# A change to a kernel

A Trainium2 kernel in raw Bass. Each change is traced through the code before it is run; then its result is given, and at the end why.

## The inputs

From the reference program:

~~~python
D_MODEL = 1024
BATCH = 1
SEQ = 2048
DEPTH = 1
DEC_BATCH = 8
DEC_SEQ = 16
PAST_LEN = 128
CHUNK = 64
D_CONV = 512
CONV_WIDTH = 31
D_SG = 512
SG_HEADS = 4
SG_HEAD_DIM = D_SG // SG_HEADS
SG_CHUNK = 128
D_MIX = D_CONV + D_SG
N_MEM = 256
X_HEADS = 4
X_HEAD_DIM = D_MODEL // X_HEADS
N_GROUPS = 4
EXPERTS_PER_GROUP = 8
N_EXPERTS = N_GROUPS * EXPERTS_PER_GROUP
TOP_K = 2
D_EXPERT = 512
MOE_BLOCK = 128
EPS = 1e-6
kernel_name = "hybrid_conv_sgmlp_memxattn_hmoe_stream_step"
~~~

The reference program's inputs, by name, type and shape:

~~~text
x_prompt: float32 [1, 2048, 1024]
x_sample: float32 [8, 16, 1024]
mem_prompt: float32 [1, 256, 1024]
state_conv: float32 [1, 8, 30, 512]
cache_mem_k: float32 [1, 8, 256, 4, 256]
cache_mem_v: float32 [1, 8, 256, 4, 256]
g_mix: float32 [1, 1024]
w_in: float32 [1, 1024, 2048]
conv_w: float32 [1, 31, 512]
conv_b: float32 [1, 512]
ln_conv_g: float32 [1, 512]
ln_conv_b: float32 [1, 512]
ln_v_g: float32 [1, 512]
ln_v_b: float32 [1, 512]
w_sg: float32 [1, 4, 128, 128]
b_sg: float32 [1, 4, 128]
w_out: float32 [1, 1024, 1024]
g_mem: float32 [1, 1024]
w_mk: float32 [1, 1024, 1024]
w_mv: float32 [1, 1024, 1024]
g_xattn: float32 [1, 1024]
w_xq: float32 [1, 1024, 1024]
w_xo: float32 [1, 1024, 1024]
g_ffn: float32 [1, 1024]
w_router_group: float32 [1, 1024, 4]
b_router_group: float32 [1, 4]
w_router_expert: float32 [1, 4, 1024, 8]
b_router_expert: float32 [1, 4, 8]
w_expert_gate: float32 [1, 32, 1024, 512]
w_expert_up: float32 [1, 32, 1024, 512]
w_expert_down: float32 [1, 32, 512, 1024]
g_final: float32 [1024]
~~~

## The kernel

This version passes the check below. Parts that the changes do not touch are left out, as marked.

~~~python
from contextlib import ExitStack, contextmanager
import numpy as np
import concourse.bass as bass
from concourse import mybir
F32 = mybir.dt.float32
I32 = mybir.dt.int32
U32 = mybir.dt.uint32
ALU = mybir.AluOpType
ACT = mybir.ActivationFunctionType
X = mybir.AxisListType.X
P = 128
D = 1024
KD = D // P
NT = 17
PT = 16
SEQS, SLEN = 8, 16
DC = 512
CG = DC // P
TAPS = 31
# ... lines 20 to 23 left out
NG, EPG, NE = 4, 8, 32
DE = 512
KE = DE // P
TOK = NT * P
# ... lines 28 to 30 left out
HALF = P // LANES
EPL = NE // LANES
REG = CAP + P
EARLY = 11
STEPS_MIN = PAIRS // P
LAST = 4
QUAD = 32
QUADS = P // QUAD
# ... lines 39 to 41 left out
EXPERT_COLS = 3 * 4096
# ... lines 43 to 48 left out
        self.v, self.half, self.par = v, half, par
    def at(self, k):
        par = (self.par + k) % 2
        return Tile(self.v + k, self.half + (self.par + k - par) // 2, par)
    def exists(self, n=NT):
        return not isinstance(self.v, int) or 0 <= self.v < n
def fixed(v):
    return Tile(v, v // 2, v % 2)
def need(eng, sem, value):
    if isinstance(value, int) and value <= 0:
        return
    eng.wait_ge(sem, value)
# ... lines 61 to 69 left out
def build(nc, I, O):
# ... lines 71 to 86 left out
    with top:
        def alloc(stack):
            def sb(name, shape, dt=F32):
                return stack.enter_context(nc.sbuf_tensor(name, shape, dt))
# ... lines 91 to 98 left out
        sb, _, sem = alloc(top)
# ... lines 100 to 102 left out
        h3_d = nc.dram_tensor("h3_scratch", [TOK + P, D], F32, kind="Internal").ap()
# ... lines 104 to 107 left out
        ident = sb("ident", [P, P])
# ... lines 109 to 129 left out
        def settle(eng):
            eng.sem_inc(settled[eng], 1)
# ... lines 132 to 160 left out
        def load_split(sp, dst, src, signal, width=D):
# ... lines 162 to 166 left out
        def turn_split(dve, dst, src):
            return dve.transpose(dst.rearrange("p k (b r) -> p b k r", r=QUAD), src.rearrange("p (b a k) -> p b k a", b=QUADS, a=QUAD))
        def row(dram, t):
            return dram[bass.ds(t.v, 1), :, :].rearrange("a p d -> (a p) d")
        with one_stage() as st:
# ... lines 172 to 177 left out
            hT = [spare[1 + i].rearrange("p (k n) -> p k n", k=KD) for i in range(2)]
# ... lines 179 to 217 left out
            pst = pb("a_pst", [P, 4, P])
            psx = pb("a_psx", [P, CG, P])
# ... lines 220 to 235 left out
            with nc.Block() as block:
# ... lines 237 to 551 left out
                def _(dve):
                    def conv(pair_half, first, taps):
                        base = pair_half * (4 * TAPS) + first * TAPS
# ... lines 555 to 571 left out
                    def conv_sample(taps):
                        base = (PT // 2) * 4 * TAPS
# ... lines 574 to 713 left out
                def _(pe):
                    def turn_first():
                        pe.wait_ge(S["normed"], 1)
                        for k in range(KD):
                            last = pe.transpose((pst if k < 4 else psy)[:, k % 4, :], xn[:].rearrange("p (j k) -> p k j", k=KD)[:, k, :], ident[:])
                            if k % 4 == 3:
                                last.then_inc(S["turned"], 1)
                    def turn_x(t, half):
                        pe.wait_ge(S["normed"], t.v + 1)
                        if t.v == 1 and half == 0:
                            pe.wait_ge(S["first_half"], 1)
                        need(pe, S["hT_done"], 2 * t.v + half)
                        for j in range(4):
                            k = 4 * half + j
                            last = pe.transpose(pst[:, j, :], xn[:].rearrange("p (j k) -> p k j", k=KD)[:, k, :], ident[:])
                        last.then_inc(S["turned"], 1)
# ... lines 730 to 898 left out
        with one_stage() as st:
# ... lines 900 to 906 left out
            pst = [pb(f"q_pst{i}", [P, 8, P]) for i in range(2)]
# ... lines 908 to 910 left out
            with nc.Block() as block:
# ... lines 912 to 954 left out
                def _(dve):
# ... lines 956 to 967 left out
                    dve.tensor_copy(qT[:], pst[1][:]).then_inc(S["t_done"], 1)
# ... lines 969 to 1041 left out
        with one_stage() as st:
# ... lines 1043 to 1058 left out
            S = {n: sem("s_" + n) for n in ("zeroed q_only ka_psum kb_psum ka_done kb_done s_psum o_psum o_done oT_psum max_done nb_done "
                                            "exp_done rc_done prob_done pT_psum pT_done oT_done h2T_done").split()}
            x1n_here = [sem(f"s_x1n_here{i}") for i in range(2)]
            with nc.Block() as block:
                @block.sync
                def _(sp):
# ... lines 1065 to 1072 left out
                    sp.wait_ge(S["s_psum"], 2)
                    for i in range(4, SEQS):
                        load_cache(sp, "cache_mem_v", i, late[i % 4], value_here[i])
                    sp.wait_ge(x1n_here[0], 16 * QUADS)
# ... lines 1077 to 1086 left out
                def _(act):
# ... lines 1088 to 1091 left out
                    for i in range(SEQS):
                        act.wait_ge(S["ka_psum"], i + 1)
                        if i >= 4:
                            act.wait_ge(S["s_psum"], 1)
                        act.activation(KTs[i % 4][:, :, 0:P], psa[:], ACT.Copy).then_inc(S["ka_done"], 1)
# ... lines 1097 to 1104 left out
                    act.activation(o_tok[:, 0:512], pso[:, 0:512], ACT.Copy).then_inc(S["o_done"], 1)
                    act.wait_ge(S["oT_psum"], 1)
                    act.activation(qT[:], psa[:], ACT.Copy).then_inc(S["oT_done"], 1)
                @block.vector
                def _(dve):
                    dve.wait_ge(S["zeroed"], 1)
                    spread(dve.tensor_copy, qT[:], 1, "q_only")
                    for i in range(SEQS):
                        if i == 1:
                            dve.wait_ge(x1n_here[1], 16 * QUADS)
                            turn_split(dve, h2T[1][:], x1n[1][:]).then_inc(S["h2T_done"], 1)
                        dve.wait_ge(S["kb_psum"], i + 1)
                        if i >= 4:
                            dve.wait_ge(S["s_psum"], 1)
                        dve.tensor_copy(KTs[i % 4][:, :, P:2 * P], psb[:]).then_inc(S["kb_done"], 1)
                    dve.wait_ge(S["s_psum"], 2)
                    dve.tensor_reduce(mx[:], pss[:], X, ALU.max).then_inc(S["max_done"], 1)
                    dve.wait_ge(S["max_done"], 1)
                    dve.tensor_scalar(nb[:], mx[:], -SCALE, None, ALU.mult).then_inc(S["nb_done"], 1)
# ... lines 1124 to 1126 left out
                    dve.tensor_tensor(prob[:], prob[:], rc[:].unsqueeze(2).to_broadcast([P, HEADS, NMEM]), ALU.mult).then_inc(S["prob_done"], 1)
# ... lines 1128 to 1132 left out
                def _(pe):
# ... lines 1134 to 1143 left out
                    def scores(u):
# ... lines 1145 to 1152 left out
                        last.then_inc(S["s_psum"], 1)
# ... lines 1154 to 1191 left out
                    for c in range(8):
                        last = pe.transpose(psa[:, c, :], o_tok[:, P * c:P * c + P], ident[:])
                    last.then_inc(S["oT_psum"], 1)
                    next_scores(12, 4)
        def load_part(eng, e, base, n, r):
            name, k, here = (("w_expert_gate", KD, gate_here), ("w_expert_up", KD, up_here), ("w_expert_down", KE, down_here))[n]
            need(eng, here, 16 * r)
            if not isinstance(r, int):
# ... lines 1200 to 1206 stand in the diff
            x2 = [sb(f"r_x2{i}", [P, D]) for i in range(2)]
            h3 = [sb(f"r_h3{i}", [P, D]) for i in range(2)]
            h3T = sb("r_h3T", [P, KD, P])
            h3s = sb("r_h3s", [P, D])
            gf = sb("r_gffn", [P, D])
# ... lines 1212 to 1254 left out
            pst = pb("r_pst", [P, KD, P])
            pss = pss_r
            psx = pb("r_psx", [P, D])
# ... lines 1258 to 1277 left out
            steps_row = sb("p_steps_row", [1, 4, NS], I32)
            loads_row = sb("p_loads_row", [1, 3, NE], I32)
            count = sb("p_count", [1, 1], I32)
            most = sb("p_most", [1, 1])
# ... lines 1282 to 1288 stand in the diff
            sg = x1r[1][:, 0:DE]
            hb = x1r[1][:, DE:2 * DE]
            hT = x1r[0][:, 0:KE * P].rearrange("p (k n) -> p k n", k=KE)
# ... lines 1292 to 1299 left out
            oidx = [sb(f"f_oidx{i}", [P, 1], I32) for i in range(2)]
            sidx = sb("f_sidx", [P, 1], I32)
# ... lines 1302 to 1306 left out
            psh = psr[:].rearrange("p (j n) -> p j n", j=4)
            psh_hi = psu[:, 256:512].rearrange("p (j n) -> p j n", j=2)
            ups = [psu[:, 0:256], psk[:, 0:256]]
            names = ("consts iotas squares1 eps1 rstd1 h2T_done s_psum max_done nb_done exp_done rc_done prob_done "
# ... lines 1311 to 1316 left out
            x2_out = [sem(f"r_x2_out{i}") for i in range(2)]
            h3_out = [sem(f"r_h3_out{i}") for i in range(2)]
            probs_here = sem("r_probs_here")
# ... lines 1320 to 1326 stand in the diff
            xr_here = [sem(f"f_xr_here{i}") for i in range(2)]
            out_out = [sem(f"f_out_out{i}") for i in range(2)]
            pair_here = [sem(f"e_pair_here{i}") for i in range(2)]
            spair_here = [sem(f"e_spair_here{i}") for i in range(2)]
            x_here = [sem(f"e_x_here{i}") for i in range(2)]
            y_out = [sem(f"e_y_out{i}") for i in range(2)]
            def count_pairs(eng):
                eng.wait_ge(T["count_known"], 1)
                return eng.value_load(count[0:1, 0:1], min_val=(STEPS_MIN + 1 - LAST) // 2, max_val=(STEPS_MAX + 1 - LAST) // 2)
            def expert_steps(eng, pairs, work):
                for t in range(1, 4):
                    work(fixed(t))
# ... lines 1339 to 1349 left out
            with nc.Block() as block:
                @block.sync
                def _(sp):
# ... lines 1353 to 1361 left out
                    def store_h3(i):
                        sp.wait_ge(S["h3_done"], i + 1)
                        sp.dma_start(h3_d[P * i + P:P * i + 2 * P, :], h3[i % 2][:]).then_inc(h3_out[i % 2], 16)
# ... lines 1365 to 1378 left out
                    for s in range(NT + 1):
# ... lines 1380 to 1392 left out
                        if s == NT - 1:
                            sp.wait_ge(S["s_psum"], NT - 1)
# ... lines 1395 to 1399 left out
                    sp.wait_ge(S["p_turned"], 1)
                    sp.wait_ge(S["prob_out"], 16 * (NT - 2))
                    for n in range(2):
# ... lines 1403 to 1409 stand in the diff
                    with sp.Fori(0, NE - 3) as g:
                        r = g + 3
                        free = sp.value_load(loads_row[0:1, 0, bass.ds(r, 1)], min_val=1, max_val=STEPS_MAX + 1)
                        e = sp.value_load(loads_row[0:1, 1, bass.ds(r, 1)], min_val=0, max_val=NE - 1)
                        base = sp.value_load(loads_row[0:1, 2, bass.ds(r, 1)], min_val=0, max_val=2 * EXPERT_COLS)
                        sp.wait_ge(T["gate_done"], free)
                        settle(sp)
                        load_part(sp, e, base, 0, r)
                        sp.wait_ge(T["up_done"], free)
                        settle(sp)
                        load_part(sp, e, base, 1, r)
                        sp.wait_ge(T["down_done"], free)
                        settle(sp)
                        load_part(sp, e, base, 2, r)
                    pairs = count_pairs(sp)
                    for i in range(2):
                        sp.wait_ge(y_out[i], 16 * (pairs + 2 - i))
# ... lines 1427 to 1432 left out
                    for here in (gate_here, up_here, down_here):
                        sp.wait_ge(here, 16 * NE)
                @block.gpsimd
                def _(pool):
                    pool.iota(iota4[:], [[1, NG]], base=0, channel_multiplier=0, allow_small_or_imprecise_dtypes=True).then_inc(S["iotas"], 1)
                    pool.iota(iota32[:], [[1, NE]], base=0, channel_multiplier=0, allow_small_or_imprecise_dtypes=True).then_inc(S["iotas"], 1)
                    pool.affine_select(out=lower[:], in_=ones[:], compare_op=ALU.is_gt, fill=0.0, base=0,
                                       pattern=[[1, P]], channel_multiplier=-1).then_inc(S["iotas"], 1)
                    pool.iota(tokens_f[:], [[P, NT], [0, 2]], base=P, channel_multiplier=1, allow_small_or_imprecise_dtypes=True).then_inc(S["iotas"], 1)
                    pool.iota(bidx[:], [[0, 1]], base=0, channel_multiplier=1, allow_small_or_imprecise_dtypes=True).then_inc(S["lists"], 1)
                    for lane in range(LANES):
                        pool.iota(first_row[:, lane:lane + 1], [[0, 1]], base=EPL * REG * lane, channel_multiplier=HALF, allow_small_or_imprecise_dtypes=True).then_inc(S["lists"], 1)
                        pool.memset(last_row[:, lane:lane + 1], float(EPL * REG * (lane + 1) - HALF)).then_inc(S["lists"], 1)
                    pool.memset(zero[:], 0.0).then_inc(S["lists"], 1)
                    pool.iota(prio[:, 0:2], [[HALF + 1, 2]], base=HALF - P, channel_multiplier=0, allow_small_or_imprecise_dtypes=True).then_inc(S["lists"], 1)
                    pool.iota(prio[:, 2:EPL], [[1, EPL - 2]], base=4 * HALF - P + 2, channel_multiplier=0, allow_small_or_imprecise_dtypes=True).then_inc(S["lists"], 1)
                    pool.memset(prio[:, EPL:EPL + 1], float(EPL - P)).then_inc(S["lists"], 1)
                    pool.iota(prio[:, EPL + 1:NE], [[1, EPL - 1]], base=3 * HALF - P + EPL + 1, channel_multiplier=0, allow_small_or_imprecise_dtypes=True).then_inc(S["lists"], 1)
                    pool.memset(load[:, 1, 0:1], 1.0).then_inc(S["lists"], 1)
                    pool.iota(load[:, 2, :], [[1, NE]], base=0, channel_multiplier=0, allow_small_or_imprecise_dtypes=True).then_inc(S["lists"], 1)
                    pool.iota(load[:, 3, 0:EPL], [[0, EPL // 2], [EXPERT_COLS, 2]], base=EXPERT_COLS, channel_multiplier=0, allow_small_or_imprecise_dtypes=True).then_inc(S["lists"], 1)
                    pool.memset(load[:, 3, EPL:NE], 0.0).then_inc(S["lists"], 1)
                    pool.iota(slot_base[:], [[0, EPL // 2], [EXPERT_COLS, 2]], base=EXPERT_COLS, channel_multiplier=0).then_inc(S["lists"], 1)
                    pool.iota(place_f[:, 0, :], [[0, 2]], base=PT * P, channel_multiplier=1, allow_small_or_imprecise_dtypes=True).then_inc(S["iotas"], 1)
                    pool.iota(place_f[:, 1:NT, :], [[P, PT], [0, 2]], base=0, channel_multiplier=1, allow_small_or_imprecise_dtypes=True).then_inc(S["iotas"], 1)
                    def rms1(i):
                        pool.wait_ge(S["squares1"], i)
                        need(pool, S["exp_done"], i - 1)
                        settle(pool)
                        pool.tensor_scalar(rs1[:, 0:1], ss1[:], EPS, SCALE ** -2, ALU.add, ALU.mult).then_inc(S["eps1"], 1)
# ... lines 1463 to 1471 left out
                    def scatter_slots(i):
                        pool.wait_ge(S["slot"], i + 1)
                        for k in range(2):
                            settle(pool)
                            pool.indirect_dma_start(out=table_d, out_offset=bass.IndirectOffsetOnAxis(ap=slot_i[i % 2][:, k:k + 1], axis=0),
                                                    in_=val[i % 2][:, k, :], in_offset=None).then_inc(scattered[i % 2], 16)
                    def fetch_pairs(t, dst, here):
                        for lane in range(LANES):
                            base = pool.value_load(steps_row[0:1, lane, bass.ds(t.v, 1)], min_val=0, max_val=NE * REG - HALF)
                            pool.dma_start(dst[HALF * lane:HALF * lane + HALF, :], table_d[bass.ds(base, HALF), :]).then_inc(here, 16)
                    def fetch(t):
                        need(pool, T["token_done"], t.v - 1)
                        settle(pool)
                        fetch_pairs(t, pair[t.par], pair_here[t.par])
                    def fetch_again(t):
                        need(pool, F["added"], 2 * t.v - 2)
                        settle(pool)
# ... lines 1489 to 1499 stand in the diff
                        settle(pool)
                        pool.indirect_dma_start(out=yb[t.par][:], out_offset=None, in_=x2_d.rearrange("t p d -> (t p) d"),
                                                in_offset=bass.IndirectOffsetOnAxis(ap=stoken[t.par][:], axis=0)).then_inc(xr_here[t.par], 16)
                    def scatter_x(t):
                        pool.wait_ge(F["added"], 2 * t.v + 2)
                        settle(pool)
                        pool.indirect_dma_start(out=x2_d.rearrange("t p d -> (t p) d"),
                                                out_offset=bass.IndirectOffsetOnAxis(ap=stoken[t.par][:], axis=0),
                                                in_=yb[t.par][:], in_offset=None).then_inc(y_out[t.par], 16)
# ... lines 1509 to 1512 left out
                    def scatter_out(t):
# ... lines 1514 to 1516 left out
                        pool.indirect_dma_start(out=O["y_p"].rearrange("b t d -> (b t) d"),
                                                out_offset=bass.IndirectOffsetOnAxis(ap=oidx[t.par][:], axis=0),
                                                in_=zb[t.par][:], in_offset=None, bounds_check=PT * P - 1, oob_is_err=False).then_inc(out_out[t.par], 16)
                    def early():
                        for i in range(2):
                            pool.wait_ge(scattered[i], 32 * ((EARLY + 2 - i) // 2))
                            pool.wait_ge(h3_out[i], 16 * ((EARLY + 2 - i) // 2))
                        for dst, here in ((pair[0], pair_here[0]), (spair[0], spair_here[0])):
                            for lane in range(LANES):
                                pool.dma_start(dst[HALF * lane:HALF * lane + HALF, :],
                                               table_d[EPL * REG * lane:EPL * REG * lane + HALF, :]).then_inc(here, 16)
# ... lines 1528 to 1555 left out
                    rstd(fixed(0))
                    scatter_out(fixed(0))
                    pairs = count_pairs(pool)
                    def work(t, j=-LAST):
                        gather_x(t)
                        if j < LAST - 2:
                            gather(t.at(2))
                        if j < LAST - 3:
                            fetch(t.at(3))
                        if j < LAST - 1:
                            fetch_again(t.at(1))
                            if j == 1:
                                pool.drain()
                            scatter_x(t)
                        else:
# ... lines 1571 to 1577 stand in the diff
                                pool.wait_ge(out_out[i], 16 * (pairs + LAST // 2 - i))
                                settle(pool)
                            pool.wait_ge(F["oidx"], 2 * (pairs + LAST // 2))
                            settle(pool)
# ... lines 1582 to 1584 left out
                        if j < LAST - 1:
                            scatter_out(t)
                    expert_steps(pool, pairs, work)
                    pool.wait_ge(F["ending_scaled"], 1)
                    pool.indirect_dma_start(out=O["y_s"].rearrange("b t d -> (b t) d"),
                                            out_offset=bass.IndirectOffsetOnAxis(ap=sidx[:], axis=0),
                                            in_=zb[1][:], in_offset=None, bounds_check=P - 1, oob_is_err=False).then_inc(F["ending_rows"], 16)
                    pool.indirect_dma_start(out=O["y_p"].rearrange("b t d -> (b t) d"),
                                            out_offset=bass.IndirectOffsetOnAxis(ap=oidx[1][:], axis=0),
                                            in_=zb[1][:], in_offset=None, bounds_check=PT * P - 1, oob_is_err=False).then_inc(F["ending_rows"], 16)
                    pool.wait_ge(F["ending_rows"], 32)
                @block.scalar
                def _(act):
                    act.dma_start(gf[:], I["g_ffn"].partition_broadcast(P).rearrange("p a d -> p (a d)")).then_inc(S["consts"], 16)
                    def square1(i):
# ... lines 1600 to 1602 left out
                        act.activation(pst[:].rearrange("p k n -> p (k n)"), x1r[i % 2][:], ACT.Square, scale=1 / 32, accum_out=ss1[:]).then_inc(S["squares1"], 1)
                    def pT_out(i):
                        act.wait_ge(S["p_turned"], 1)
                        need(act, S["o_psum"], i)
                        act.activation(pT, pst[:], ACT.Copy).then_inc(S["pT_last"], 1)
                    def h3T_out(i):
                        act.wait_ge(S["turned"], i - (NT - 3))
                        need(act, S["r_psum"], i)
                        act.activation(h3T[:], pst[:], ACT.Copy).then_inc(S["h3T_last"], 1)
# ... lines 1612 to 1644 left out
                    def silu(t):
                        act.wait_ge(T["gate_done"], t.v + 2)
                        need(act, T["h_done"], 2 * t.v)
                        act.activation(sg[:], psg[:], ACT.Silu).then_inc(T["silu_done"], 1)
# ... lines 1649 to 1668 stand in the diff
                            need(act, F["squares"], 2 * t.v + m)
                            if m == 0:
                                need(act, F["summed"], t.v)
                            if not isinstance(t.v, int):
# ... lines 1673 to 1689 stand in the diff
                        squares(t)
                    expert_steps(act, pairs, work)
                @block.vector
                def _(dve):
# ... lines 1694 to 1699 left out
                    def h2T_out(i):
                        need(dve, x1n_here[i % 2], 16 * QUADS * ((i - 1) // 2))
                        need(dve, S["s_psum"], i - 2)
                        turn_split(dve, h2T[i % 2][:], x1n[i % 2][:]).then_inc(S["h2T_done"], 1)
                    def pT_out(i):
                        dve.wait_ge(probs_here, 16 * QUADS * i)
                        need(dve, S["o_psum"], i)
                        turn_split(dve, pT, probs).then_inc(S["pT_done"], 1)
                    def h3T_out(i):
                        dve.wait_ge(h3s_here, 16 * QUADS * (i + 1))
                        need(dve, S["r_psum"], i)
                        turn_split(dve, h3T[:], h3s[:]).then_inc(S["h3T_done"], 1)
                    def softmax(i):
                        dve.wait_ge(S["s_psum"], i)
# ... lines 1714 to 1718 left out
                        dve.tensor_scalar(nb[:], mx[:], rs1[:, 1:2], -1.0, ALU.mult, ALU.mult).then_inc(S["nb_done"], 1)
# ... lines 1720 to 1723 left out
                        dve.tensor_tensor(prob[:], prob[:], rc[:].unsqueeze(2).to_broadcast([P, HEADS, NMEM]), ALU.mult).then_inc(S["prob_done"], 1)
                    def add_x2(i):
# ... lines 1726 to 1728 left out
                        dve.tensor_tensor(x2[i % 2][:], psx[:], x1r[i % 2][:], ALU.add).then_inc(S["x2_done"], 1)
                    def make_h3(i):
                        dve.wait_ge(S["rstd"], i + 1)
                        need(dve, h3_out[i % 2], 16 * (i // 2))
                        dve.scalar_tensor_tensor(out=h3[i % 2][:], in0=x2[i % 2][:], scalar=rs[:, 1:2], in1=gf[:],
                                                 op0=ALU.mult, op1=ALU.mult).then_inc(S["h3_done"], 1)
# ... lines 1735 to 1781 left out
                    def place(i):
# ... lines 1783 to 1798 left out
                        put(dve.scalar_tensor_tensor(out=val[par][:, :, 2], in0=sooner_f[par][:], scalar=NOWHERE, in1=place_f[:, i, :], op0=ALU.mult, op1=ALU.add), "rank2")
# ... lines 1800 to 1805 left out
                        ins.then_inc(T["link"], 1)
                        dve.wait_ge(T["link"], n[0])
                    def lanes(ap):
# ... lines 1809 to 1820 stand in the diff
                        for m in range(2):
                            if m == 0 and not (isinstance(t.v, int) and t.v == 0):
                                dve.wait_ge(T["up_half"], t.v)
                            else:
                                dve.wait_ge(T["up_done"], t.v + 2)
                            c = slice(256 * m, 256 * m + 256)
                            up = psu[:, c] if isinstance(t.v, int) and t.v == 0 else ups[m]
                            dve.tensor_tensor(hb[:, c], up, sg[:, c], ALU.mult).then_inc(T["h_done"], 1)
                    def hT_out(t):
                        dve.wait_ge(T["h_turned"], 2 * t.v + 2)
                        dve.wait_ge(T["down_done"], t.v + 1)
                        dve.tensor_copy(hT[:, 2:4, :], psh_hi).then_inc(T["hT_hi"], 1)
                    def rows(t):
# ... lines 1834 to 1836 left out
                        dve.tensor_copy(stoken[t.par][:], spair[t.par][:, 0:1]).then_inc(T["stoken_done"], 1)
                        dve.tensor_copy(oidx[t.par][:], spair[t.par][:, 2:3]).then_inc(F["oidx"], 1)
                    def add_x(t):
                        dve.wait_ge(xr_here[t.par], 16 * (t.half + 1))
                        for m in range(2):
                            dve.wait_ge(T["down_done"] if m else T["y_half"], t.v + 1 + m)
                            c = slice(512 * m, 512 * m + 512)
                            dve.scalar_tensor_tensor(out=yb[t.par][:, c], in0=psx[:, c], scalar=spair[t.par][:, 1:2], in1=yb[t.par][:, c],
                                                     op0=ALU.mult, op1=ALU.add).then_inc(F["added"], 1)
                    def scale(t, done="scaled"):
# ... lines 1847 to 1850 left out
                        dve.scalar_tensor_tensor(out=zb[t.par][:], in0=yb[t.par][:], scalar=frs[:, t.par:t.par + 1], in1=gl[:],
                                                 op0=ALU.mult, op1=ALU.mult).then_inc(F[done], 1)
                    def pad_early():
                        dve.wait_ge(S["pad_psum"], 1)
                        dve.tensor_scalar(pad[:], psk[0:1, 64:64 + NE].rearrange("p (l e) -> p l e", l=LANES)[:, :, 0], float(HALF), float(HALF),
                                          ALU.min, ALU.subtract).then_inc(S["pad_size"], 1)
                        dve.wait_ge(S["pad_size"], 1)
# ... lines 1858 to 1866 stand in the diff
                        if 1 <= s - 1 < NT - 1:
                            pT_out(s - 1)
                        if 0 <= s - 2 < NT - 2:
                            h3T_out(s - 2)
                        if s == EARLY + 4:
                            pad_early()
                            tokens(fixed(0))
                            rows(fixed(0))
# ... lines 1875 to 1922 left out
                    dve.tensor_scalar(tab[:, 2:3], passed[:, 0, 0:1], float(EPL - 1), None, ALU.min).then_inc(T["listed"], 1)
                    dve.tensor_scalar(tab[:, 3:4], wanted[:], 16.0, None, ALU.mult).then_inc(T["listed"], 1)
# ... lines 1925 to 1936 left out
                    dve.wait_ge(S["s_psum"], NT - 1)
# ... lines 1938 to 1943 left out
                    pairs = count_pairs(dve)
# ... lines 1945 to 1949 left out
                    def scale_sample():
# ... lines 1951 to 1953 left out
                        dve.scalar_tensor_tensor(out=sample, in0=sample, scalar=frs[:, 2:3], in1=gl[:],
                                                 op0=ALU.mult, op1=ALU.mult).then_inc(F["sample_done"], 1)
                    def work(t, j=-LAST):
# ... lines 1957 to 1959 left out
                        if j == LAST - 1:
# ... lines 1961 to 1963 left out
                        if j < LAST - 1:
                            xT_out(t.at(1))
# ... lines 1966 to 1968 left out
                        scale(t, "scaled" if j < LAST - 1 else "ending_scaled")
                    expert_steps(dve, pairs, work)
                @block.tensor
# ... lines 1972 to 1978 stand in the diff
                    def scores(i, n):
                        if n == 0:
                            need(pe, S["h2T_done"], i - 1)
# ... lines 1982 to 1985 left out
                        if n == 1:
                            last.then_inc(S["s_psum"], 1)
                    def turn_h3(i):
                        pe.wait_ge(S["h3_done"], i + 1)
                        pe.wait_ge(S["pT_last" if i == NT - 2 else "h3T_last"], 1)
                        for k in range(KD):
                            last = pe.transpose(pst[:, k, :], h3[i % 2][:].rearrange("p (j k) -> p k j", k=KD)[:, k, :], ident[:])
# ... lines 1993 to 2014 left out
                    def ranks(i):
# ... lines 2016 to 2018 left out
                        need(pe, S["total_done"], i)
                        need(pe, S["rk"], i)
                        if i > EARLY:
# ... lines 2022 to 2035 stand in the diff
                        return pe.value_load(slot_base[0:1, bass.ds(e, 1)], min_val=EXPERT_COLS, max_val=2 * EXPERT_COLS), wanted
                    def both(out, xt, base, at, start, stop, n=512):
                        pe.matmul(out[0:HALF, :], xt[:, 0:HALF], W[:, bass.ds(base + at, n)], start=start, stop=stop)
                        return pe.matmul(out[HALF:P, :], xt[:, HALF:P], W[:, at:at + n], start=start, stop=stop)
# ... lines 2040 to 2046 stand in the diff
                        last.then_inc(T["h_turned"], 1)
# ... lines 2048 to 2054 stand in the diff
                        last.then_inc(T["gate_done"], 1)
                        pe.wait_ge(up_here, wanted)
                        need(pe, T["h_done"], 2 * t.v)
                        for m in range(2):
                            if m and isinstance(t.v, int) and t.v == 1:
                                pe.wait_ge(T["loads_known"], 1)
                            for k in range(KD):
# ... lines 2062 to 2080 stand in the diff
                    def gate_early(ks):
# ... lines 2082 to 2087 stand in the diff
                            last.then_inc(T["gate_done"], 1)
                    def up_early(ks):
                        if ks[0] == 0:
                            pe.wait_ge(up_here, 32)
                        for k in ks:
                            last = product(psu, k, 4096 + 512 * k, k == KD - 1)
                        if ks[-1] == KD - 1:
                            last.then_inc(T["up_done"], 1)
                    def turn_h_early():
                        pe.wait_ge(S["lg_done"], 2 * NT)
                        for m in range(2):
                            pe.wait_ge(T["h_done"], m + 1)
                            for k in (2 * m, 2 * m + 1):
                                last = pe.transpose(psh[:, k, :], hb[:, P * k:P * k + P], ident[:])
                            last.then_inc(T["h_turned"], 1)
                    def down_early():
                        pe.wait_ge(down_here, 32)
                        pe.wait_ge(S["x2_done"], NT)
                        pe.wait_ge(T["hT_lo"], 1)
                        pe.wait_ge(T["hT_hi"], 1)
                        for n in range(2):
# ... lines 2109 to 2113 left out
                            last.then_inc(T["down_done" if n else "y_half"], 1)
                    def turn_plan(m):
                        pe.wait_ge(T["listed"], 2 * m + 1)
                        for j in range(2):
                            last = pe.transpose(psp[0:1, 2 * m + j, :], tab[:, 2 * m + j:2 * m + j + 1], ident[:])
                        last.then_inc(T["turned"], 1)
                    pe.sem_inc(S["s_psum"], 1)
                    pe.sem_inc(T["gate_done"], 1)
                    pe.sem_inc(T["up_done"], 1)
                    pe.sem_inc(T["down_done"], 1)
                    for s in range(NT):
                        if s == EARLY + 4:
                            pe.wait_ge(S["total_done"], EARLY + 1)
                            pe.wait_ge(S["rk"], EARLY + 1)
# ... lines 2128 to 2137 stand in the diff
                        if 0 <= s - 1 < NT:
                            residual(s - 1, 0)
                            residual(s - 1, 1)
# ... lines 2141 to 2166 left out
                    for j in range(3):
                        last = pe.matmul(psk[0:1, NE * j:NE * j + NE], cols[:, j + 1:j + 2], at_place[:], start=True, stop=True)
                    last.then_inc(T["sorted"], 1)
# ... lines 2170 to 2177 stand in the diff
_INS = ["x_prompt", "x_sample", "mem_prompt", "state_conv", "cache_mem_k", "cache_mem_v", "g_mix", "w_in", "conv_w", "conv_b",
        "ln_conv_g", "ln_conv_b", "ln_v_g", "ln_v_b", "w_sg", "b_sg", "w_out", "g_mem", "w_mk", "w_mv", "g_xattn", "w_xq",
        "w_xo", "g_ffn", "w_router_group", "b_router_group", "w_router_expert", "b_router_expert", "w_expert_gate",
        "w_expert_up", "w_expert_down", "g_final"]
_OUTS = {"y_p": (1, 2048, D), "y_s": (SEQS, SLEN, D), "state_p": (HIST, DC), "state_s": (SEQS, HIST, DC),
         "k": (NMEM, D), "v": (NMEM, D), "sgv": (P, DC)}
def kernel(**inputs):
# ... lines 2185 to 2187 left out
    arrays, I, O = {}, {}, {}
    for name in _INS:
        a = np.ascontiguousarray(inputs[name])
        arrays[f"in_{name}"] = a
        I[name] = nc.dram_tensor(f"in_{name}", a.shape, mybir.dt.from_np(a.dtype), kind="ExternalInput").ap()
    for name, shape in _OUTS.items():
        O[name] = nc.dram_tensor(f"out_{name}", shape, F32, kind="ExternalOutput").ap()
# ... lines 2195 to 2199 left out
~~~

## The check

Each version is built for the chip and then run in the instruction-level simulator with its race detector on. The run must end, and the outputs must be finite and agree with the reference within bounds. A version can fail by a data race, a semaphore race, a deadlock, NaN or inf, wrong values, a read of memory that it has not written, or a refusal by the build. The simulator fills memory that was never written with NaN and refuses most reads of bytes that still belong to an earlier tile. The race detector takes semaphore waits and drains, with what follows from them, as order. Queue order serves between TensorE's matmuls and transposes, except in the row-tile case below; on another engine it does not order a compute instruction's write after an earlier compute instruction's read, whatever the distance. It also counts as data races, when nothing orders them, two engines on one PSUM bank and 32-partition quadrant, reads included; two matmuls from different row tiles of one tiling mode into one bank and quadrant; and two Pool instructions in which different Q7 cores both read or both write the same 16 partitions, the cores being counted from each operand's start partition. A wait on an engine's compute instruction covers its earlier compute instructions. Most reads of SBUF or PSUM bytes last written under another tensor's name are refused, padding included.

## Change 1, to the kernel above

~~~diff
--- before.py
+++ after.py
@@ -1200,7 +1200,7 @@
                 settle(eng)
             dst = W[:, base + 4096 * n:base + 4096 * n + 4096] if isinstance(base, int) else W[:, bass.ds(base + 4096 * n, 4096)]
             eng.dma_start(dst.rearrange("p (k n) -> p k n", k=k),
-                          I[name][0][bass.ds(e, 1), :, :].rearrange("a (k p) n -> p (a k) n", p=P)).then_inc(here, 16)
+                          I[name][0][bass.ds(e, 1), :, :].rearrange("a (k p) n -> p (a k) n" if n == 2 else "a (p k) n -> p (a k) n", p=P)).then_inc(here, 16)
         with one_stage() as st:
             sb, pb, sem = alloc(st)
             x1r = [sb(f"r_x1r{i}", [P, D]) for i in range(2)]
@@ -1282,7 +1282,7 @@
             most_i = sb("p_most_i", [1, 1], I32)
             pair = [sb(f"e_pair{i}", [P, 3]) for i in range(2)]
             spair = [sb(f"e_spair{i}", [P, 3]) for i in range(2)]
-            token = [sb(f"e_token{i}", [P, 1], I32) for i in range(2)]
+            token = [sb(f"e_token{i}", [P, QUADS], I32) for i in range(2)]
             stoken = [sb(f"e_stoken{i}", [P, 1], I32) for i in range(2)]
             xg = x1n
             xT = [h2T[1], h2T[0]]
@@ -1320,7 +1320,7 @@
             h3s_here = sem("r_h3s_here")
             scattered = [sem(f"r_scattered{i}") for i in range(2)]
             e_names = ("counted listed turned placed sorted link steps_known slots_known loads_known count_known "
-                     "token_done stoken_done x_turned xT_done gate_done up_half up_done down_done y_half silu_done h_done h_turned "
+                     "token_done stoken_done first_here first_turned first_lo xT_done gate_done up_half up_done down_done y_half silu_done h_done h_turned "
                      "hT_lo hT_hi").split()
             T = {n: sem("e_" + n) for n in e_names}
             F = {n: sem("f_" + n) for n in "gl_here squares summed rstd scaled oidx added sidx sample_here sample_square sample_sum sample_rstd sample_done sample_out ending_rows ending_scaled".split()}
@@ -1403,7 +1403,7 @@
                         load_part(sp, 1, 2 * EXPERT_COLS, n, 2)
                     sp.wait_ge(S["h3_done"], NT)
                     sp.dma_start(gl[:], I["g_final"].rearrange("(a d) -> a d", a=1).partition_broadcast(P).rearrange("p a d -> p (a d)")).then_inc(F["gl_here"], 16)
-                    sp.wait_ge(x_here[1], 16)
+                    sp.wait_ge(T["first_here"], 16)
                     for n in (2,):
                         load_part(sp, 1, 2 * EXPERT_COLS, n, 2)
                     sp.wait_ge(T["loads_known"], 1)
@@ -1489,11 +1489,18 @@
                         fetch_pairs(t, spair[t.par], spair_here[t.par])
                     def gather(t):
                         pool.wait_ge(T["token_done"], t.v + 1)
-                        need(pool, T["x_turned"], 2 * (t.v - 1))
+                        need(pool, T["xT_done"], t.v - 1)
                         settle(pool)
-                        pool.indirect_dma_start(out=xg[t.par][:], out_offset=None,
-                                                in_=h3_d[0:P * (EARLY + 2), :] if isinstance(t.v, int) and t.v == 0 else h3_d,
-                                                in_offset=bass.IndirectOffsetOnAxis(ap=token[t.par][:], axis=0)).then_inc(x_here[t.par], 16)
+                        if isinstance(t.v, int) and t.v == 1:
+                            pool.indirect_dma_start(out=xg[1][:], out_offset=None, in_=h3_d,
+                                                    in_offset=bass.IndirectOffsetOnAxis(ap=token[1][:, 0:1], axis=0)).then_inc(T["first_here"], 16)
+                            return
+                        h3_rows = h3_d[0:P * (EARLY + 2), :] if isinstance(t.v, int) and t.v == 0 else h3_d
+                        for b in range(QUADS):
+                            c = D // QUADS
+                            pool.indirect_dma_start(out=xg[t.par][:, c * b:c * b + c], out_offset=None,
+                                                    in_=h3_rows.rearrange("t (q c) -> (t q) c", q=QUADS),
+                                                    in_offset=bass.IndirectOffsetOnAxis(ap=token[t.par][:, b:b + 1], axis=0)).then_inc(x_here[t.par], 16)
                     def gather_x(t):
                         pool.wait_ge(T["stoken_done"], t.v + 1)
                         need(pool, y_out[1 - t.par], 16 * (t.half + t.par))
@@ -1571,7 +1578,7 @@
                             pool.wait_ge(F["sample_sum"], 1)
                             pool.tensor_tensor(frs[:, 2:3], fsum[:, 2:3], mhalf[:], ALU.pow).then_inc(F["sample_rstd"], 1)
                             for i in range(2):
-                                pool.wait_ge(x_here[i], 16 * (pairs + LAST // 2))
+                                pool.wait_ge(x_here[i], 16 * QUADS * (pairs + LAST // 2 - i))
                                 settle(pool)
                                 pool.wait_ge(pair_here[i], 32 * (pairs + LAST // 2))
                                 settle(pool)
@@ -1649,20 +1656,15 @@
                     def hT_out(t):
                         act.wait_ge(T["h_turned"], 2 * t.v + 1)
                         act.wait_ge(T["down_done"], t.v + 1)
-                        act.activation(hT[:, 0:2, :], psh[:, 0:2, :], ACT.Copy).then_inc(T["hT_lo"], 1)
-                    def xT_out(t):
-                        act.wait_ge(T["x_turned"], 2 * t.v + 1)
-                        need(act, T["up_done"], t.v)
-                        act.activation(xT[t.par][:, 0:4, :], pst[:, 0:4, :], ACT.Copy).then_inc(T["xT_done"], 1)
+                        for k in range(2):
+                            act.activation(hT[:, k, :], psh[:, k, :], ACT.Copy).then_inc(T["hT_lo"], 1)
                     gate_exps(NT - 1)
                     act.wait_ge(S["x2_done"], NT - 1)
                     silu(fixed(0))
                     act.wait_ge(S["x2_done"], NT)
                     act.wait_ge(T["h_turned"], 2)
                     for m in range(2):
-                        act.activation(hT[:, 2 * m:2 * m + 2, :], psh[:, 2 * m:2 * m + 2, :], ACT.Copy).then_inc(T["hT_hi" if m else "hT_lo"], 1)
-                    act.wait_ge(S["s_psum"], NT - 1)
-                    xT_out(fixed(1))
+                        act.activation(hT[:, 2 * m:2 * m + 2, :], psh[:, 2 * m:2 * m + 2, :], ACT.Copy).then_inc(T["hT_hi" if m else "hT_lo"], 1 if m else 2)
                     def squares(t):
                         for m in range(2):
                             act.wait_ge(F["added"], 2 * t.v + m + 1)
@@ -1673,17 +1675,16 @@
                                 settle(act)
                             act.activation(junk_f, yb[t.par][:, 512 * m:512 * m + 512], ACT.Square, scale=1 / 32,
                                            accum_out=fss[:, t.par, m:m + 1]).then_inc(F["squares"], 1)
+                    act.wait_ge(S["s_psum"], NT - 1)
+                    act.wait_ge(T["first_turned"], 1)
+                    act.activation(xT[1][:, 0:4, :], pst[:, 0:4, :], ACT.Copy).then_inc(T["first_lo"], 1)
                     act.wait_ge(S["r_psum"], NT)
                     squares(fixed(0))
                     pairs = count_pairs(act)
                     def work(t, j=-LAST):
                         silu(t)
                         hT_out(t)
-                        if j < LAST - 1:
-                            xT_out(t.at(1))
-                        else:
-                            act.wait_ge(T["xT_done"], 4 * (pairs + 2))
-                            settle(act)
+                        if j == LAST - 1:
                             act.wait_ge(F["sample_here"], 16)
                             act.activation(pst[:].rearrange("p k n -> p (k n)"), sample, ACT.Square, scale=1 / 32,
                                            accum_out=fss[:, 2, 0:1]).then_inc(F["sample_square"], 1)
@@ -1809,12 +1810,26 @@
                         return ap.rearrange("p a (l e) -> p a l e", l=LANES)
                     def tokens(t):
                         dve.wait_ge(pair_here[t.par], 32 * (t.half + 1))
-                        need(dve, x_here[t.par], 16 * t.half)
-                        dve.tensor_copy(token[t.par][:], pair[t.par][:, 0:1]).then_inc(T["token_done"], 1)
+                        if isinstance(t.v, int) and t.v == 1:
+                            dve.tensor_copy(token[1][:, 0:1], pair[1][:, 0:1]).then_inc(T["token_done"], 1)
+                            return
+                        if isinstance(t.v, int) and t.v == 3:
+                            dve.wait_ge(T["first_here"], 16)
+                        need(dve, x_here[t.par], 16 * QUADS * (t.half - t.par))
+                        for b in range(QUADS):
+                            for q in range(QUADS):
+                                last = dve.tensor_scalar(token[t.par][QUAD * q:QUAD * q + QUAD, b:b + 1], pair[t.par][QUAD * b:QUAD * b + QUAD, 0:1],
+                                                         float(QUADS), float(q), ALU.mult, ALU.add)
+                        last.then_inc(T["token_done"], 1)
                     def xT_out(t):
-                        dve.wait_ge(T["x_turned"], 2 * t.v + 2)
+                        if isinstance(t.v, int) and t.v == 1:
+                            dve.wait_ge(T["first_turned"], 2)
+                            need(dve, T["up_done"], t.v)
+                            dve.tensor_copy(xT[1][:, 4:8, :], pst[:, 4:8, :]).then_inc(T["xT_done"], 1)
+                            return
+                        dve.wait_ge(x_here[t.par], 16 * QUADS * (t.half + 1 - t.par))
                         need(dve, T["up_done"], t.v)
-                        dve.tensor_copy(xT[t.par][:, 4:8, :], pst[:, 4:8, :]).then_inc(T["xT_done"], 1)
+                        turn_split(dve, xT[t.par][:], xg[t.par][:]).then_inc(T["xT_done"], 1)
                     def hidden(t):
                         dve.wait_ge(T["silu_done"], t.v + 1)
                         need(dve, T["h_turned"], 2 * t.v)
@@ -1858,9 +1873,8 @@
                         dve.tensor_tensor(total[0:1, 0:NE:EPL], total[0:1, 0:NE:EPL], pad[:], ALU.subtract).then_inc(S["padded"], 1)
                     def xT_early():
                         dve.wait_ge(S["s_psum"], NT - 2)
-                        dve.wait_ge(T["x_turned"], 2)
-                        for m in range(2):
-                            dve.tensor_copy(xT[0][:, 4 * m:4 * m + 4, :], pst[:, 4 * m:4 * m + 4, :]).then_inc(T["xT_done"], 1)
+                        dve.wait_ge(x_here[0], 16 * QUADS)
+                        turn_split(dve, xT[0][:], xg[0][:]).then_inc(T["xT_done"], 1)
                     for s in range(NT):
                         if 1 <= s and s + 1 < NT:
                             h2T_out(s + 1)
@@ -1972,7 +1986,7 @@
                 def _(pe):
                     def turn_p(i):
                         pe.wait_ge(S["prob_done"], i)
-                        pe.wait_ge(T["xT_done"], 2)
+                        pe.wait_ge(S["squares1"], NT - 1)
                         for k in range(KD):
                             last = pe.transpose(pst[:, k, :], prob.rearrange("p h (j k) -> p k (h j)", k=KD)[:, k, :], ident[:])
                         last.then_inc(S["p_turned"], 1)
@@ -2022,14 +2036,12 @@
                             pe.wait_ge(S["padded"], 1)
                         pe.matmul(psk[:, 0:NE], lower[:], picked[i % 2][:], start=True, stop=False)
                         pe.matmul(psk[:, 0:NE], ones[:], total[:], start=False, stop=True).then_inc(S["rank_psum"], 1)
-                    def turn_x(t, ks):
-                        if ks[0] == 0:
-                            pe.wait_ge(x_here[t.par], 16 * (t.half + 1))
-                            need(pe, T["xT_done"], 2 * t.v)
-                        for k in ks:
-                            last = pe.transpose(pst[:, k, :], xg[t.par][:, P * k:P * k + P], ident[:])
-                        if ks[-1] in (3, 7):
-                            last.then_inc(T["x_turned"], 1)
+                    def turn_first():
+                        pe.wait_ge(T["first_here"], 16)
+                        for k in range(KD):
+                            last = pe.transpose(pst[:, k, :], xg[1][:].rearrange("p (j k) -> p k j", k=KD)[:, k, :], ident[:])
+                            if k in (3, 7):
+                                last.then_inc(T["first_turned"], 1)
                     def weights(t):
                         e = pe.value_load(steps_row[0:1, 2, bass.ds(t.v, 1)], min_val=0, max_val=EPL - 1)
                         wanted = pe.value_load(steps_row[0:1, 3, bass.ds(t.v, 1)], min_val=16, max_val=16 * NE)
@@ -2040,7 +2052,7 @@
                     def turn_h(t, m):
                         pe.wait_ge(T["h_done"], 2 * t.v + m + 1)
                         if m == 0:
-                            need(pe, T["hT_lo"], t.v)
+                            need(pe, T["hT_lo"], 2 * t.v)
                             need(pe, T["hT_hi"], t.v)
                         for k in (2 * m, 2 * m + 1):
                             last = pe.transpose(psh_hi[:, k - 2, :] if m else psh[:, k, :], hb[:, P * k:P * k + P], ident[:])
@@ -2048,7 +2060,7 @@
                     def work(t, j=-LAST):
                         base, wanted = second if isinstance(t.v, int) and t.v == 1 else weights(t)
                         pe.wait_ge(gate_here, wanted)
-                        pe.wait_ge(T["xT_done"], 2 * t.v + 2)
+                        pe.wait_ge(T["xT_done"], t.v + 1)
                         need(pe, T["silu_done"], t.v)
                         for k in range(KD):
                             last = both(psg, xT[t.par][:, k, :], base, 512 * k, k == 0, k == KD - 1)
@@ -2062,19 +2074,18 @@
                                 last = both(ups[m], xT[t.par][:, k, :], base, 4096 + 512 * k + 256 * m, k == 0, k == KD - 1, 256)
                             last.then_inc(T["up_done" if m else "up_half"], 1)
                         turn_h(t, 0)
-                        if j < LAST - 1:
-                            turn_x(t.at(1), (0, 1, 2, 3))
-                            turn_x(t.at(1), (4, 5, 6, 7))
                         turn_h(t, 1)
                         pe.wait_ge(down_here, wanted)
                         need(pe, F["added"], 2 * t.v)
-                        for m in range(2):
-                            pe.wait_ge(T["hT_hi" if m else "hT_lo"], t.v + 1)
+                        for k in range(2):
+                            pe.wait_ge(T["hT_lo"], 2 * t.v + k + 1)
                             for n in range(2):
-                                for k in (2 * m, 2 * m + 1):
-                                    last = both(psx[:, 512 * n:512 * n + 512], hT[:, k, :], base, 8192 + 1024 * k + 512 * n, k == 0, k == KE - 1)
-                                if m:
-                                    last.then_inc(T["down_done" if n else "y_half"], 1)
+                                both(psx[:, 512 * n:512 * n + 512], hT[:, k, :], base, 8192 + 1024 * k + 512 * n, k == 0, False)
+                        pe.wait_ge(T["hT_hi"], t.v + 1)
+                        for n in range(2):
+                            for k in (2, 3):
+                                last = both(psx[:, 512 * n:512 * n + 512], hT[:, k, :], base, 8192 + 1024 * k + 512 * n, False, k == KE - 1)
+                            last.then_inc(T["down_done" if n else "y_half"], 1)
                     def product(out, k, at, stop):
                         pe.matmul(out[0:HALF, :], xT[0][:, k, 0:HALF], W[:, EXPERT_COLS + at:EXPERT_COLS + at + 512], start=(k == 0), stop=stop)
                         return pe.matmul(out[HALF:P, :], xT[0][:, k, HALF:P], W[:, at:at + 512], start=(k == 0), stop=stop)
@@ -2082,6 +2093,7 @@
                         if ks[0] == 0:
                             pe.wait_ge(gate_here, 32)
                             pe.wait_ge(S["exp_done"], NT - 1)
+                            pe.wait_ge(T["xT_done"], 1)
                         for k in ks:
                             last = product(psg, k, 512 * k, k == KD - 1)
                         if ks[-1] == KD - 1:
@@ -2128,10 +2140,6 @@
                             pe.matmul(psk[:, 64:64 + NE], ones[:], total[:], start=True, stop=True).then_inc(S["pad_psum"], 1)
                         if 2 <= s < NT:
                             scores(s, 0)
-                            if s + 1 == NT:
-                                pe.wait_ge(S["squares1"], NT - 1)
-                                turn_x(fixed(0), (0, 1, 2, 3))
-                                turn_x(fixed(0), (4, 5, 6, 7))
                             scores(s, 1)
                         if 0 <= s - 3 < NT:
                             ranks(s - 3)
@@ -2170,8 +2178,8 @@
                     pe.wait_ge(T["steps_known"], 1)
                     pairs = count_pairs(pe)
                     second = weights(fixed(1))
-                    turn_x(fixed(1), (0, 1, 2, 3))
-                    turn_x(fixed(1), (4, 5, 6, 7))
+                    turn_first()
+                    pe.wait_ge(T["first_lo"], 1)
                     expert_steps(pe, pairs, work)
         r_stack.close()
         e_stack.close()
~~~

### Trace

1. Inventory, in diff order.
- `load_part`: gate and up rows are read as `(p k)`, down stays `(k p)`.
- `token` grows from [P,1] to [P,4].
- `x_turned` goes. `first_here`, `first_turned` and `first_lo` arrive.
- SP waits `first_here` where it waited `x_here[1]`.
- `gather` waits `xT_done`, issues one DMA for t=1 and four column-block DMAs otherwise.
- The final `x_here` counts change.
- ACT: `hT_out` splits in two, per-step `xT_out` goes, `first_lo` is added.
- DVE: `tokens`, `xT_out` and `xT_early` change.
- PE: `turn_p`, `turn_first`, `hT_lo` counts, down loop order, `gate_early`.

2. Does the new layout give the right numbers? `tokens` writes `token[32q+r, b] = 4*pair[32b+r] + q`. Gather b reads h3 viewed as `(t q) c` with c=256, so `xg[32q+r, 256b+j] = h3[token(32b+r), 256q+j]`. `turn_split` views source column 256b+8a+k and transposes 32x32 blocks: `xT[32q+a, k, 32b+r] = h3[token(32b+r), 256q+8a+k]`. With p=32q+a the feature is 8p+k. The weight view `a (p k) n -> p (a k) n` puts row 8p+k at partition p, block k, which agrees. The down weights meet `hT`, still made from contiguous 128-column blocks of `hb`, and keep `(k p)`.

3. Is t=1 in the same layout? `turn_first` takes `xg[1]` as `p (j k) -> p k j`, so partition j, block k holds feature 8j+k. Its gather uses one whole-row index from `token[1][:, 0:1]`, unscaled. Same layout.

4. Operands. The 16 `tensor_scalar` calls have one tensor input, immediates, and partition starts 0/32/64/96. With one input none of these calls can be the first instruction of the two-input quadrant hang in the Trainium skill on VectorE. Values stay under 4*(TOK+P)=9216, exact in fp32. All four token columns on all quadrants are written before `last.then_inc`. For t=0, h3 is sliced to 1664 rows, or 6656 quarter rows, holding the same tokens as before.

5. Token reuse. Even: t=2 waits `x_here[0]` 64*(1-0)=64, exactly gather 0's four DMAs; t=4 waits 128. Odd: t=3 has 64*(1-1)=0, skipped by `need`, but `first_here` 16 is waited explicitly; t=5 waits 64, gather 3. A middle t=8 waits 256, from gathers 0,2,4,6. The completion rule for DMAs asks for the full count, and every wait uses it. Gather t+2 follows `xT_done >= t+1`, after `xT_out(t)` saw its own 64, so groups do not mix on a semaphore.

6. `xg` reuse. `gather(2)` needs `xT_done` 1, set by `xT_early` after reading `xg[0]`. `gather(3)` needs 2; the second increment comes from the DVE copy after `first_turned` 2, so all eight PE reads of `xg[1]` are over. `gather(0)` overwrites `x1n[0]`; it waits `token_done` 1, which DVE issues at s=15, after `h2T_out(16)`. That closes it.

7. `xT` reuse. `xT[0]` is `h2T[1]`; `xT_early` waits `s_psum` 15, the count after scores(15). `xT[1]` is `h2T[0]`; ACT waits 16 before its half, and DVE's printed wait for `NT - 1` stands ahead of the step loop. The unseen call place of `xT_out(fixed(1))` is not altered by the diff. Later, `up_done >= t` means up(t-2) is finished, counting the initial increment. For t=1 PE waits `first_lo` 1 and `xT_done` 2, covering both halves. `gate_early` gains `xT_done` 1, replacing the order once given through `turn_p`.

8. `pst` banks. `turn_p` now waits `squares1` 16, ACT's last junk write there. `turn_first` fills k=0..3 in the first bank, then k=4..7 in the second. ACT reads the first after `first_turned` 1 and DVE the second after 2, so there is no shared bank. At the end ACT writes `pst` for the sample without its old `xT_done` wait. Its earlier `silu(fixed(1))` waited `gate_done` 3, which PE reaches only after `xT_done` 2, hence after the DVE read. The removed wait leaves no gap.

9. `hT_lo` counts. The early copy adds 2; `down_early` asks 1. At t=1 `turn_h` asks 2, and the down loop asks 3 then 4, which the two ACT copies supply. At t=2: 4, 5, 6. Does an increment of 2 on a compute instruction pass? The skill's overview says compute semaphores increment by 1, stated beside the DMA rule of 16; nothing printed shows the builder refusing 2. It remains a small doubt. At the last step t the same 2t+1, 2t+2 hold.

10. Down products. Order is k=0 on both banks of `psx`, k=1 on both, then k=2,3 per bank. Per the skill on PSUM, `first_mm` clears only its own bank and written quadrants. The two row halves of `both` write partitions 0-63 and 64-127, and the two n groups sit in different banks, so none clears another. DVE reads bank n only after `y_half` or `down_done`; PE returns after `added` 2t. `psh_hi` in `psu` is protected for the next up by the retained `hT_hi` wait of t+1.

11. Cycles. ACT waits `first_turned` before `squares(0)`; PE gets there through `steps_known`, at the point where ACT used to wait for `x_turned` 3. PE waits `first_lo`, which depends only on ACT reaching it. In work(t), DVE's `xT_out(t+1)` needs gather(t+1), issued in Pool's work(t-1) before that step's scatter, whose own gate is xT(t-1). At t=1 it needs gather(2), outside work, wanting `xT_done` 1. DVE in `xT_early` waits for gather(0), which hangs on `token_done` 1 and `early`. No loop closes.

12. Final counts. Each parity has pairs+2 steps; odd lacks t=1 on `x_here`, giving pairs+1 groups of 64. The wait `16*QUADS*(pairs + 2 - i)` is that exactly. Pool `pair_here` is unchanged.

13. Weighing. The riskiest new access is DVE reading all of `xg` filled by four gathers, closed by `x_here` at 64 per group with t=1 moved to its own semaphore. The remaining doubts are the increment of 2 and the unseen alias and call lines. The forecast is a run that ends with matching outputs.

Verdict before the run: it passes the check (chance of passing: 82 in 100).

### Result

The version passed the check. It also gave the right result on a Trainium2 chip.

## Why change 1 passed

A near version failed with a semaphore race:

~~~text
SemaphoreRace: SP (I-7943) waits for semaphore $230 e_x_here1 >= 16, which can be met by Pool (I-8508) (incremented it to 16) and also by Pool (I-8517) (incremented it to 64): on hardware the wait may pass after either.
~~~

From that version to this one (the hunks that bear on the fault; 3 others are left out):

~~~diff
--- before.py
+++ after.py
@@ -1321,5 +1321,5 @@
             scattered = [sem(f"r_scattered{i}") for i in range(2)]
             e_names = ("counted listed turned placed sorted link steps_known slots_known loads_known count_known "
-                     "token_done stoken_done xT_done gate_done up_half up_done down_done y_half silu_done h_done h_turned "
+                     "token_done stoken_done first_here first_turned first_lo xT_done gate_done up_half up_done down_done y_half silu_done h_done h_turned "
                      "hT_lo hT_hi").split()
             T = {n: sem("e_" + n) for n in e_names}
@@ -1404,5 +1404,5 @@
                     sp.wait_ge(S["h3_done"], NT)
                     sp.dma_start(gl[:], I["g_final"].rearrange("(a d) -> a d", a=1).partition_broadcast(P).rearrange("p a d -> p (a d)")).then_inc(F["gl_here"], 16)
-                    sp.wait_ge(x_here[1], 16)
+                    sp.wait_ge(T["first_here"], 16)
                     for n in (2,):
                         load_part(sp, 1, 2 * EXPERT_COLS, n, 2)
@@ -1492,4 +1492,8 @@
                         need(pool, T["xT_done"], t.v - 1)
                         settle(pool)
+                        if isinstance(t.v, int) and t.v == 1:
+                            pool.indirect_dma_start(out=xg[1][:], out_offset=None, in_=h3_d,
+                                                    in_offset=bass.IndirectOffsetOnAxis(ap=token[1][:, 0:1], axis=0)).then_inc(T["first_here"], 16)
+                            return
                         h3_rows = h3_d[0:P * (EARLY + 2), :] if isinstance(t.v, int) and t.v == 0 else h3_d
                         for b in range(QUADS):
@@ -1575,5 +1579,5 @@
                             pool.tensor_tensor(frs[:, 2:3], fsum[:, 2:3], mhalf[:], ALU.pow).then_inc(F["sample_rstd"], 1)
                             for i in range(2):
-                                pool.wait_ge(x_here[i], 16 * QUADS * (pairs + LAST // 2))
+                                pool.wait_ge(x_here[i], 16 * QUADS * (pairs + LAST // 2 - i))
                                 settle(pool)
                                 pool.wait_ge(pair_here[i], 32 * (pairs + LAST // 2))
@@ -1804,5 +1811,10 @@
                     def tokens(t):
                         dve.wait_ge(pair_here[t.par], 32 * (t.half + 1))
-                        need(dve, x_here[t.par], 16 * QUADS * t.half)
+                        if isinstance(t.v, int) and t.v == 1:
+                            dve.tensor_copy(token[1][:, 0:1], pair[1][:, 0:1]).then_inc(T["token_done"], 1)
+                            return
+                        if isinstance(t.v, int) and t.v == 3:
+                            dve.wait_ge(T["first_here"], 16)
+                        need(dve, x_here[t.par], 16 * QUADS * (t.half - t.par))
                         for b in range(QUADS):
                             for q in range(QUADS):
@@ -1811,5 +1823,10 @@
                         last.then_inc(T["token_done"], 1)
                     def xT_out(t):
-                        dve.wait_ge(x_here[t.par], 16 * QUADS * (t.half + 1))
+                        if isinstance(t.v, int) and t.v == 1:
+                            dve.wait_ge(T["first_turned"], 2)
+                            need(dve, T["up_done"], t.v)
+                            dve.tensor_copy(xT[1][:, 4:8, :], pst[:, 4:8, :]).then_inc(T["xT_done"], 1)
+                            return
+                        dve.wait_ge(x_here[t.par], 16 * QUADS * (t.half + 1 - t.par))
                         need(dve, T["up_done"], t.v)
                         turn_split(dve, xT[t.par][:], xg[t.par][:]).then_inc(T["xT_done"], 1)
~~~

The easiest place to break is the odd-parity gather semaphore. `gather` issues four DMAs per step onto `x_here[t.par]`, each `.then_inc(x_here[t.par], 16)`. SP, however, needs to know only that the t=1 rows are in, and it used to wait `sp.wait_ge(x_here[1], 16)`.

The near version kept that wait while four DMAs fed the semaphore. Its message says the value `e_x_here1 >= 16` can be met by Pool (I-8508), "incremented it to 16", and by Pool (I-8517), "incremented it to 64". Any of several increments can satisfy the wait, so it names no particular transfer; that rule is the message's. The Trainium skill on DMA adds that increments of DMAs in flight on one semaphore can fill each other's count.

Here t=1 returns early after a single DMA with `.then_inc(T["first_here"], 16)`, and SP waits `T["first_here"], 16`, the full count of the only increment. The remaining odd counts are shifted to match: `16 * QUADS * (t.half + 1 - t.par)`, `16 * QUADS * (t.half - t.par)` and the final `16 * QUADS * (pairs + LAST // 2 - i)`. Token reuse at t=3 gets its own wait on `first_here`. DVE and PE take t=1 through `first_turned` and `first_lo`.

The trace in hindsight. The forecast was right. Steps 5 and 12 decided it: t=1 has its own semaphore, later odd waits ask 64 per group, and the final count is pairs+1 groups for odd parity. The trace never tested SP's `first_here` wait against the partial count of 16 on `x_here[1]`, the near version's fault; step 13 only names the separate semaphore.

Step 7 rested on the left-out call place of `xT_out(fixed(1))`. The result settles the doubt in step 9: the build and the chip accept the increment of 2 on `hT_lo`.

To carry over. When one DMA becomes several on a shared semaphore, recheck every wait on it, on other engines too, for a value below the group's full count. If one trip gets its own semaphore, recount the later and final waits of that parity.
